# A change to a kernel

A Trainium2 kernel in Tile for eight cores. Each change is traced through the code before it is run; then its result is given, and at the end why.

## The inputs

From the reference program:

~~~python
D_MODEL = 2048
BATCH = 1
SEQ = 512
DEPTH = 1
CTX_LEN = 256
GRID_W = 64
MIX_W = D_MODEL
HY_W = MIX_W // 2
HY_HEADS = 8
S5_W = MIX_W - HY_W
S5_GROUP = 16
S5_GROUPS = S5_W // S5_GROUP
S5_STATE = 64
HY_ORDER = 2
HY_BANDS = 16
HY_EMB = 1 + 2 * HY_BANDS
HY_FFN = 64
HY_DECAY_TARGET = 1e-2
HY_DECAY_FAST = 0.3
HY_DECAY_SLOW = 1.5
SHORT_K = 3
D_FF = -(-8 * D_MODEL // (3 * 256)) * 256
EPS = 1e-6
kernel_name = 'hymba_style_hyena_s5_dit_block'
_first_inputs = setup_float32
_narrow_inputs = setup_float32
~~~

## The kernel

This version passes the check below. Parts that the changes do not touch are left out, as marked.

~~~python
import math
import numpy as np
import ml_dtypes
from concourse import mybir
import concourse.bass as bass
F32 = mybir.dt.float32
BF = mybir.dt.bfloat16
AF = mybir.ActivationFunctionType
ALU = mybir.AluOpType
ALL = ("core_a", "core_b", "hbm")
GROUPS = [list(range(8))]
EPS = 1e-6
MAGIC = 12582912.0
# ... lines 14 to 38 left out
def _tables():
# ... lines 40 to 44 left out
    dft = np.stack([pk(np.cos(sym)), pk(np.sin(sym))], 1)
    fil = np.stack([pk(np.cos(lag)), pk(np.sin(lag))], 1)
# ... lines 47 to 53 left out
    cf = np.zeros((128, 128 + 128 + 128 + 4 + 96), np.float32)
# ... lines 55 to 64 left out
MUL, ADD, SUB = ALU.mult, ALU.add, ALU.subtract
# ... lines 66 to 68 left out
def _body(tc, ins, outs):
    nc = tc.nc
    V, S, G, T, Y = nc.vector, nc.scalar, nc.gpsimd, nc.tensor, nc.sync
    dft_np, fil_np, z_np, cf_np, cb_np = _tables()
    kscr = nc.dram_tensor("kscr", [16, 8, 240], BF)
    dft_d = nc.inline_tensor(dft_np, name="dft_tab")
    fil_d = nc.inline_tensor(fil_np, name="fil_tab")
    z_d = nc.inline_tensor(z_np, name="z_tab")
    cf_d = nc.inline_tensor(cf_np, name="cf_tab")
    cb_d = nc.inline_tensor(cb_np, name="cb_tab")
    def mm(out, lhsT, rhs, start=True, stop=True):
        return T.matmul(out, lhsT, rhs, start=start, stop=stop, skip_group_check=True)
    def tt(eng, out, a, b, op):
        return eng.tensor_tensor(out, a, b, op)
    def ts(eng, out, a, s1, op0, s2=None, op1=None):
        if op1 is None:
            return eng.tensor_scalar(out, a, s1, None, op0)
        return eng.tensor_scalar(out, a, s1, s2, op0, op1)
    def stt(out, a, s, b, op0, op1, **k):
        return V.scalar_tensor_tensor(out, a, s, b, op0, op1, **k)
    def after(dma, prereq):
        tc.add_manual_dep(dma.ins, prereq.ins.name,
# ... lines 91 to 94 left out
    per = es.enter_context(tc.sbuf_pool(name="per", bufs=1))
    ps = es.enter_context(tc.psum_pool(name="ps", bufs=8))
    midc = tc.sbuf_pool(name="mid", bufs=1, side="left")
    mid = midc.__enter__()
    early = tc.sbuf_pool(name="early", bufs=1, side="right")
    ep = early.__enter__()
    def bank(shape=(128, 512), dt=F32, name="b", long=False):
        return ps.tile(list(shape), dt, name=name, tag="psl" if long else "ps", bufs=2 if long else 6)
    halfc = per.tile([128, 16], F32, name="halfc")
    V.memset(halfc[:], -0.5)
    pid = Y.partition_id()
    xx = mid.tile([96, 2, 2048], BF, name="xx", tag="big")
    S.dma_start(out=xx[0:64, 0, :], in_=ins["x"][0])
    S.dma_start(out=xx[64:96, 0, :], in_=ins["ctx"][0])
    cw = ep.tile([32, 128], BF, name="cw")
    S.dma_start(out=cw[0:16, :], in_=ins["c"][0].rearrange("(k p) -> k p", p=128))
    S.dma_start(out=cw[16:32, :], in_=ins["c_ctx"][:].rearrange("(k p) -> k p", p=128))
    cb = per.tile([128, 144], BF, name="cb")
    S.dma_start(out=cb[:], in_=cb_d[:, :])
    warm = per.tile([128, 1], F32, name="warm")
    S.activation(warm[:], halfc[:, 0:1], AF.Exp)
    identb = cb[:, 0:128]
    eye16 = cb[0:16, 128:144]
# ... lines 118 to 120 left out
        G.dma_start(out=sp4[:, q], in_=ins[nm][0].rearrange("d (p h) s -> p d (h s)", h=2))
    G.dma_start(out=ld4[:], in_=ins["s5_log_dt"][0].rearrange("d (p h) -> p d h", h=2))
# ... lines 123 to 126 left out
    G.dma_start(out=dcb[:].rearrange("p (a c) -> p a c", c=128),
                in_=ins["hy_decay"][0].rearrange("o d c -> (o d) c").unsqueeze(0).broadcast_to([128, 4, 128]))
    G.dma_start(out=zt_[:], in_=z_d[:, :])
    cf = per.tile([128, 484], F32, name="cf")
    G.dma_start(out=cf[:, 0:100], in_=cf_d[:, 0:100])
    identf = cf[:, 100:228]
    blk1 = cf[:, 228:356]
    sel8 = cf[0:8, 356:484]
    tneg = cf[:, 0:4]
    iot = cf[:, 4:100]
    ada = ins["ada_w"][0].rearrange("(k p) c -> p k c", p=128)
    adab = per.tile([1, 6, 256], BF, name="adab")
    adt = {}
    def load_ada(m):
        adt[m] = ep.tile([128, 16, 256], BF, name="ada", tag="ada", bufs=2)
        for hf in range(2):
            Y.dma_start(out=adt[m][:, hf * 8:(hf + 1) * 8], in_=ada[:, hf * 8:(hf + 1) * 8, bass.ds(pid * 256 + m * 2048, 256)])
    Y.dma_start(out=adab[:], in_=ins["ada_b"][0:1, :].rearrange("o (m c) -> o m c", m=6)[:, :, bass.ds(pid * 256, 256)])
    load_ada(0)
    load_ada(1)
    wi = ep.tile([128, 4, 16, 128], BF, name="wi")
    wv = ins["w_in"][0].rearrange("(k p) (a c) -> p a k c", p=128, a=4)
    def load_wi(a):
        return Y.dma_start(out=wi[:, a], in_=wv[:, a, :, bass.ds(pid * 128, 128)])
    Bm = mid.tile([128, 2, 8, 16], BF, name="Bm")
    Cn = mid.tile([128, 2, 2, 64], BF, name="Cn", tag="yg")
    for q, nm in enumerate(("s5_b_re", "s5_b_im")):
        Y.dma_start(out=Bm[:, q].rearrange("p (d r) c -> p d r c", d=2),
                    in_=ins[nm][0].rearrange("d g s c -> d (g s) c").rearrange("d (r x) c -> x d r c", x=128))
    for q, nm in enumerate(("s5_c_re", "s5_c_im")):
        Y.dma_start(out=Cn[:, :, q, :], in_=ins[nm][0].rearrange("d g c s -> d (g c) s").rearrange("d x s -> x d s"))
    pw = ep.tile([32, 128], BF, name="pw")
    Y.dma_start(out=pw[0:16, :], in_=ins["norm1_g"][0].rearrange("(k p) -> k p", p=128))
    Y.dma_start(out=pw[16:32, :], in_=ins["norm2_g"][0].rearrange("(k p) -> k p", p=128))
    load_wi(0)
    Et = mid.tile([128, 8, 240], BF, name="Et")
    def Em(a, x):
        return Et[:, a, (7 - x) * 16:(7 - x) * 16 + 128]
    ones = per.tile([128, 128], BF, name="ones")
    V.memset(ones[:], 1.0)
    mine3 = per.tile([128, 14], F32, name="mine3")
# ... lines 168 to 172 left out
    S.activation(xx[:, 1, 0:1024], xx[:, 0, 0:1024], AF.Square, accum_out=ssx[:, 0:1])
    stt(xx[:, 1, 1024:2048], xx[:, 0, 1024:2048], 1.0, xx[:, 0, 1024:2048], MUL, MUL, accum_out=ssx[:, 1:2])
    ts(V, ssx[:, 1:2], ssx[:, 1:2], 1.0 / 2048, MUL, EPS, ADD)
    stt(ssx[:, 2:3], ssx[:, 0:1], 1.0 / 2048, ssx[:, 1:2], MUL, ADD)
    G.tensor_tensor(ssx[:, 3:4], ssx[:, 2:3], halfc[0:96, 0:1], ALU.pow)
    G.dma_start(out=w12[0:33, 0:64], in_=ins["hy_w1"][0])
    G.dma_start(out=w12[:, 64:128], in_=ins["hy_w2"][0])
    G.dma_start(out=mv4[0:1, :], in_=ins["hy_b1"][0:1, :])
    G.dma_start(out=mv4[1:2, :], in_=ins["hy_b2"][0:1, :])
    G.dma_start(out=mv4[2:4, :], in_=ins["hy_sin_freq"][0])
    G.memset(Et[:], 0.0)
    G.tensor_copy(Et[:, :, 112:128], identb.rearrange("p (a c) -> p a c", c=16))
# ... lines 185 to 187 left out
    T.transpose(cps[:], cw[:], identb[0:32, 0:32])
    cth = ep.tile([128, 32], F32, name="cth")
    S.activation(cth[:], cps[:], AF.Tanh, scale=0.5)
    V.tensor_copy(sp4[:, 2].rearrange("p d (h s) -> p (d h) s", h=2),
                  ld4[:].rearrange("p d h -> p (d h)").unsqueeze(2).broadcast_to([4, 4, 64]))
    stt(cth[:], cth[:], 1.0, cps[:], ADD, MUL)
    cs = per.tile([128, 16, 2], BF, name="cs")
    lps = bank((128, 3, 2, 4), BF, "lps")
    for q in range(3):
        for d in range(2):
            T.transpose(lps[:, q, d, :], sp4[:, q, d, :], identb[0:4, 0:4])
    P3 = mid.tile([128, 3, 8], F32, name="P3")
    ts(V, cs[:], cth[:].rearrange("p (x k) -> p k x", x=2), 0.5, MUL)
# ... lines 201 to 203 left out
    def ada_group(psum, col, m, ct, n):
        for k in range(16):
            mm(psum[:, col, 0:n], adt[m][:, k, ct * 128:(ct + 1) * 128], cs[:, k, 0:n], start=(k == 0), stop=False)
        mm(psum[:, col, 0:n], adab[0:1, m, ct * 128:(ct + 1) * 128], ones[0:1, 0:n], start=False, stop=True)
    sc = mid.tile([128, 32, 8], F32, name="sc")
    slot = [0]
# ... lines 210 to 214 left out
    er, f1, f2, f3, f4, den, fr, fi, e2, f8, k8, php = [nt() for _ in range(12)]
    TWO_PI_S = 6.2831845
# ... lines 217 to 220 left out
    S.activation(th, x_, AF.Tanh, scale=0.5)
    decall = mid.tile([128, 4, 4, 128], BF, name="decall")
    for t in range(4):
        S.activation(decall[:, t].rearrange("p a c -> p (a c)"), dab[:], AF.Exp, scale=tneg[:, t:t + 1])
    tt(V, y_, li, dt_, MUL)
    tt(V, den, f1, f2, ADD)
    ts(V, uy, y_, INV2PI, MUL)
    V.reciprocal(den, den)
    ts(V, ky, uy, MAGIC, ADD, MAGIC, SUB)
    ts(V, om, th, -1.0, MUL, 1.0, ADD)
    tt(V, fy, uy, ky, SUB)
    V.reciprocal(om, om)
    for hf in range(2):
        ts(V, xx[:, 1, hf * 1024:(hf + 1) * 1024], xx[:, 0, hf * 1024:(hf + 1) * 1024], ssx[:, 3:4], MUL)
    ts(V, f8, fy, 8.0, MUL)
    stt(ex, th, 1.0, om, ADD, MUL)
    stt(em, th, 2.0, om, MUL, MUL)
    ts(V, k8, f8, MAGIC, ADD, MAGIC, SUB)
    tt(V, e2, ex, ex, MUL)
    tt(V, php, f8, k8, SUB)
    tt(V, e2, e2, e2, MUL)
    S.activation(s1, fy, AF.Sin, scale=TWO_PI_S)
    S.activation(sh, fy, AF.Sin, scale=TWO_PI_S / 2)
    for hf in range(2):
        tp = bank((128, 8, 96), BF, "tp")
        for k in range(8):
            T.transpose(tp[:, k, :], xs[:, (hf * 8 + k) * 128:(hf * 8 + k + 1) * 128], identb[0:96, 0:96])
        (V.tensor_copy if hf == 0 else S.copy)(xm[:, hf * 8:(hf + 1) * 8, :], tp[:, :, 0:64])
        S.copy(cm[:, hf * 8:(hf + 1) * 8, :], tp[:, :, 64:96])
    aps = bank((128, 4, 2), F32, "aps", long=True)
    for m in range(2):
        for ct in range(2):
            ada_group(aps, m * 2 + ct, m, ct, 2)
# ... lines 254 to 256 left out
    ts(V, cy, sh2, -2.0, MUL, 1.0, ADD)
# ... lines 258 to 262 left out
    stt(er, sh2, -2.0, er, MUL, ADD)
    cm1 = mid.tile([128, 4, 8], F32, name="cm1")
    cm2 = mid.tile([128, 4, 8], F32, name="cm2")
    cm3 = mid.tile([128, 4, 8], F32, name="cm3")
    cm4 = mid.tile([128, 4, 8], F32, name="cm4")
    def cpow(lo, n, base):
        br = PRt[:, 0, base:base + 1, :].broadcast_to([128, n, 8])
        bi = PRt[:, 1, base:base + 1, :].broadcast_to([128, n, 8])
        ar, ai = PRt[:, 0, 1:1 + n, :], PRt[:, 1, 1:1 + n, :]
        tt(V, cm1[:, 0:n], ar, br, MUL)
        tt(V, cm2[:, 0:n], ai, bi, MUL)
        tt(V, cm3[:, 0:n], ar, bi, MUL)
# ... lines 275 to 280 stand in the diff
    cpow(3, 2, 2)
# ... lines 282 to 289 stand in the diff
    wf = mid.tile([64, 128], F32, name="wf")
    mf = mid.tile([64, 6], F32, name="mf")
    ev1 = per.tile([128, 8, 8], F32, name="ev1")
    xall = ep.tile([128, 2, 8, 8, 64], BF, name="xall")
    call = per.tile([128, 8, 16, 32], BF, name="call", tag="c8")
    with tc.collective(replica_groups=GROUPS, shared_outs=[xall[:], ev1[:], call[:]], sems=4) as cc:
        cc.remote_dma_broadcast_einops(ev1[:], mine1[:], remote_sem=cc.sems[2], repeat="R p f -> S p R f")
        cc.remote_dma_broadcast_einops(xall[:, 0].rearrange("p r k t -> p r (k t)"), xm[:, 0:8].rearrange("p k t -> p (k t)"), remote_sem=cc.sems[0], repeat="R p f -> S p R f")
        cc.remote_dma_broadcast_einops(xall[:, 1].rearrange("p r k t -> p r (k t)"), xm[:, 8:16].rearrange("p k t -> p (k t)"), remote_sem=cc.sems[1], repeat="R p f -> S p R f")
        cc.remote_dma_broadcast_einops(call[:].rearrange("p r k t -> p r (k t)"), cm[:].rearrange("p k t -> p (k t)"), remote_sem=cc.sems[3], repeat="R p f -> S p R f")
        G.tensor_copy(rho[:], e2.unsqueeze(2).broadcast_to([128, 8, 96]))
        G.memset(rho[:, :, 0:1], 0.0)
        G.tensor_copy(wf[0:33, 0:64], w12[0:33, 0:64])
        G.tensor_copy(wf[:, 64:128], w12[:, 64:128])
        cc.wait_inc(cc.sems[2], 16, acquire=[ev1[:]])
        cc.wait_inc(cc.sems[0], 16, acquire=[xall[:, 0]])
        cc.wait_inc(cc.sems[1], 16, acquire=[xall[:, 1]])
        cc.wait_inc(cc.sems[3], 16, acquire=[call[:]])
    Bbh = mid.tile([128, 2, 8, 16], BF, name="Bbh")
# ... lines 309 to 314 stand in the diff
            src = PRt[:, q, :, d * 4:(d + 1) * 4].rearrange("p n r -> p r n")
            if d == 1:
                src = src[:, :, ::-1]
            S.copy(PX[:, q, d * 4:(d + 1) * 4], src.unsqueeze(3).broadcast_to([128, 4, 9, 16]))
    mvp = bank((64, 4), BF, "mvp")
    T.transpose(mvp[:], mv4[:], identb[0:4, 0:4])
    V.tensor_copy(mf[:, 0:2], mvp[:, 0:2])
    ts(V, mf[:, 2:4], mvp[:, 2:4], INV2PI, MUL)
    tt(V, bt[:, 0], Bm[:, 0], frb, MUL)
    tt(V, mf[:, 4:6], mf[:, 0:2], mf[:, 2:4], MUL)
    tt(V, bt[:, 1], Bm[:, 1], fib, MUL)
    tt(V, bt[:, 2], Bm[:, 1], frb, MUL)
    tt(V, bt[:, 3], Bm[:, 0], fib, MUL)
    tt(V, Bbh[:, 0], bt[:, 0], bt[:, 1], SUB)
    tt(V, Bbh[:, 1], bt[:, 2], bt[:, 3], ADD)
    hu = mid.tile([64, 512], F32, name="hu", tag="hu")
    hk = mid.tile([64, 512], F32, name="hk", tag="hk")
    h1 = mid.tile([64, 512], F32, name="h1", tag="dab")
    h2b = mid.tile([64, 512], BF, name="h2b")
    def flayer_a(l):
        hp = bank((64, 512), F32, "hp")
        if l == 0:
            mm(hp[:], wf[0:33, 0:64], zt_[:])
        else:
            mm(hp[:], wf[:, 64:128], h1[:])
        S.activation(hu[:], hp[:], AF.Identity, bias=mf[:, 4 + l:5 + l], scale=mf[:, 2 + l:3 + l])
    def flayer_b(l):
# ... lines 342 to 351 stand in the diff
    tmp4 = mid.tile([128, 4, 4, 9, 16], BF, name="tmp4", tag="t4")
    def wi_tab(d):
        lo = d
        pr, pi = PX[:, 0, d * 4:d * 4 + 4, lo:lo + 8, :], PX[:, 1, d * 4:d * 4 + 4, lo:lo + 8, :]
        br = Bbh[:, 0, d * 4:d * 4 + 4].unsqueeze(2).broadcast_to([128, 4, 8, 16])
        bi = Bbh[:, 1, d * 4:d * 4 + 4].unsqueeze(2).broadcast_to([128, 4, 8, 16])
        tm = [tmp4[:, i, :, 0:8, :] for i in range(4)]
        tt(V, tm[0], pr, br, MUL)
        tt(V, tm[1], pi, bi, MUL)
        tt(V, tm[2], pr, bi, MUL)
        tt(V, tm[3], pi, br, MUL)
        tt(V, WI[:, d * 4:d * 4 + 4, 0], tm[0], tm[1], SUB)
        tt(V, WI[:, d * 4:d * 4 + 4, 1], tm[2], tm[3], ADD)
    def co_tab(d):
        pr, pi = PX[:, 0, d * 4:d * 4 + 4], PX[:, 1, d * 4:d * 4 + 4]
# ... lines 367 to 390 stand in the diff
    mSb = per.tile([128, 2, 16], BF, name="mSb")
    for x_ in range(2):
        mA_w = stt(mA[:, x_, :].rearrange("p (r c) -> p r c", c=2), ev1v[:, 1, x_], 1.0,
                   ng[:, 0, :].rearrange("p (r c) -> p r c", c=2), ADD, MUL)
    for x_ in range(2):
        V.tensor_copy(mS[:, x_, :].rearrange("p (r c) -> p r c", c=2), ev1v[:, 0, x_])
    V.tensor_copy(mSb[:], mS[:])
    xk = lambda k: xall[:, k // 8, :, k % 8, :]
    wc = mid.tile([128, 16, 128], BF, name="wc", tag="fil")
    wx = mid.tile([128, 16, 128], BF, name="wx", tag="big")
    bcp = bank((128, 2), F32, "bcp", long=True)
    bcol = per.tile([128, 2], F32, name="bcol")
# ... lines 403 to 414 stand in the diff
    sm6 = mid.tile([2, 3, 128], BF, name="sm6")
    dbc = mid.tile([16, 8, 16], BF, name="dbc")
    w3 = mid.tile([64, 4, 128], BF, name="w3")
    cvt = mid.tile([3, 4, 128], BF, name="cvt")
    dft = mid.tile([128, 2, 4, 512], BF, name="dft")
    glw = per.tile([128, 8, 2, 128], BF, name="glw")
    glv = ins["s5_glu_w"][0].rearrange("(k p) (a c) -> p k a c", p=128, a=2)
# ... lines 422 to 437 stand in the diff
        for i in range(8):
            dp, q = hf * 4 + i // 2, i % 2
            T.transpose(wp[:, i, :], WI[:, dp, q].rearrange("p j c -> p (j c)"), identb)
        S.copy(WT[:, hf * 4:(hf + 1) * 4].rearrange("p a q s -> p (a q) s"), wp[:])
    psu = bank(name="psu")
    psc = bank((128, 256), F32, "psc")
# ... lines 444 to 474 stand in the diff
    for hf in range(2):
        pu_ = bank((128, 4, 96), F32, "pu_")
        for g4 in range(4):
            for j in range(8):
                mm(pu_[:, g4, :], Em(hf * 4 + g4, 7 - j), uv[:, j, :], start=(j == 0), stop=(j == 7))
        gs = slice(hf * 4, hf * 4 + 4)
# ... lines 481 to 486 stand in the diff
            mm(pp[:], wi[:, a + 1, k, :], xk(k), start=(k == 0), stop=(k == 15))
        return pp
    AB = mid.tile([128, 2, 4, 2, 128], BF, name="AB")
    hmt = []
    hps = []
    for t in range(4):
        hp = bank((128, 4, 128), F32, "hp3")
        mm(hp[:].rearrange("p a c -> p (a c)"), h2b[:, t * 128:(t + 1) * 128], w3[:].rearrange("p a c -> p (a c)"))
        hps.append(hp)
    for t in range(4):
        hp = hps[t]
        hm = mid.tile([128, 2, 2, 128], BF, name="hm", tag="hm", bufs=2)
        tt(V, hm[:].rearrange("p o d c -> p (o d c)"), hp[:].rearrange("p a c -> p (a c)"), decall[:, t].rearrange("p a c -> p (a c)"), MUL)
        if t == 0:
            V.memset(hm[0:1, :, 1, :], 0.0)
        habs = mid.tile([128, 2, 2, 128], BF, name="habs", tag="habs", bufs=4)
        S.activation(habs[:].rearrange("p o d c -> p (o d c)"), hm[:].rearrange("p o d c -> p (o d c)"), AF.Abs)
# ... lines 504 to 513 stand in the diff
    sps6 = bank((128, 3, 2), BF, "sps6")
    for i in range(3):
        T.transpose(sps6[:, i, :], sm6[:, i, :], identb[0:2, 0:2])
    cv = per.tile([128, 4, 3], F32, name="cv")
    S.copy(cv[:], cps2[:, :, 0:3])
    smv = per.tile([128, 3, 2], F32, name="smv")
    S.copy(smv[:].rearrange("p a b -> p (a b)"), sps6[:].rearrange("p a b -> p (a b)"))
    hb = per.tile([128, 2], F32, name="hb")
    S.mul(hb[:], smv[:, 1, :], 0.5)
    Ss = mid.tile([128, 2, 8, 96], BF, name="Ss", tag="Ss")
    def smat(d):
        for rr in range(2):
            sps_ = bank((128, 2, 2, 96), F32, "sps_")
            for r2 in range(2):
                r = rr * 2 + r2
                dp = d * 4 + r
                for h in range(2):
                    src = (U if d == 0 else UR)[:, 2 * r + h, :]
                    for q in range(2):
                        mm(sps_[h * 64:(h + 1) * 64, q, r2, :], WT[:, dp, q, h * 64:(h + 1) * 64], src)
            S.copy(Ss[:, :, d * 4 + rr * 2:d * 4 + rr * 2 + 2, :], sps_[:])
    hsb = {}
    def conv_a(a, pp):
        acc = mid.tile([128, 8, 64], F32, name="hs%d" % a)
        pv = pp[:].rearrange("p (r w) -> p r w", w=64)
        S.activation(acc[:], pv, AF.Identity, bias=cv[:, 3, a:a + 1], scale=cv[:, 1, a:a + 1])
        hsb[a] = (acc, pv)
    def conv_b(a):
        acc, pv = hsb[a]
        stt(acc[:, :, 1:64], pv[:, :, 0:63], cv[:, 0, a:a + 1], acc[:, :, 1:64], MUL, ADD)
        stt(acc[:, :, 0:63], pv[:, :, 1:64], cv[:, 2, a:a + 1], acc[:, :, 0:63], MUL, ADD)
        return acc[:].rearrange("p r w -> p (r w)")
    smat(0)
    conv_a(0, pv0)
# ... lines 548 to 561 stand in the diff
            kp = bank((16, 2, 15, 16), F32, "kp")
            for r2 in range(2):
                r = rr * 2 + r2
                for d in range(2):
# ... lines 566 to 587 stand in the diff
    Y.dma_start(out=xres[:], in_=ins["x"][0].rearrange("t d -> (t d)").rearrange("(t p f) -> p t f", t=4, p=128))
    load_ada(4)
    Y.dma_start(out=fg8[:], in_=ins["final_g"][:].rearrange("(q f) -> q f", q=8))
    zz = mid.tile([128, 2, 2, 8, 96], BF, name="zz", tag="big")
    z1, z2 = zz[:, 0], zz[:, 1]
    for d in range(2):
        ds_ = slice(d * 4, d * 4 + 4)
        cosv, sinv = csn[:, 0, ds_], csn[:, 1, ds_]
        tt(V, z1[:, 0, ds_], Ss[:, 0, ds_], cosv, MUL)
        tt(V, z2[:, 0, ds_], Ss[:, 1, ds_], sinv, MUL)
        tt(V, z1[:, 1, ds_], Ss[:, 1, ds_], cosv, MUL)
# ... lines 599 to 627 stand in the diff
    d1, d2 = Ss[:, 0, :, 0:64], Ss[:, 1, :, 0:64]
    d3, d4 = z1[:, 0, :, 0:64], z1[:, 1, :, 0:64]
    tt(V, d1, zr, ca, MUL)
    tt(V, d2, zi, sa, MUL)
    tt(V, d3, zr, sa, MUL)
    tt(V, d4, zi, ca, MUL)
    for d in range(2):
        ds_ = slice(d * 4, d * 4 + 4)
        o0 = XX[:, 0, ds_, :] if d == 0 else XX[:, 0, ds_, ::-1]
# ... lines 637 to 681 stand in the diff
    inv2 = mid.tile([128, 2], F32, name="inv2")
    tt(V, inv2[:], iv[:, :, 0], iv[:, :, 1], ADD)
    ts(V, inv2[:], inv2[:], EPS, ADD, 512.0, MUL)
    inv2_w = V.reciprocal(inv2[:], inv2[:])
    def hypoint(o, Ub):
        Yb = mid.tile([128, 2, 4, 128], BF, name="Yb", tag="Yb")
        mt = mid.tile([128, 4, 4, 128], BF, name="mt", tag="t4")
        m = [mt[:, i] for i in range(4)]
        tt(V, m[0], Ub[:, 0], H[:, 0, :, o, :], MUL)
        tt(V, m[1], Ub[:, 1], H[:, 1, :, o, :], MUL)
        tt(V, Yb[:, 0], m[0], m[1], SUB)
        tt(V, m[2], Ub[:, 0], H[:, 1, :, o, :], MUL)
        tt(V, m[3], Ub[:, 1], H[:, 0, :, o, :], MUL)
        tt(V, Yb[:, 1], m[2], m[3], ADD)
        return Yb
    def hyinv(Yb):
        yp = bank(name="yp")
        for q in range(2):
            for k in range(4):
                mm(yp[:], Yb[:, q, k, :], dft[:, q, k, :], start=(k == 0 and q == 0), stop=(k == 3 and q == 1))
        return yp
# ... lines 703 to 729 stand in the diff
    ysq = mid.tile([128, 2, 512], BF, name="ysq", tag="Yb")
    prm = lambda a: a.rearrange("p (t r i) -> p r t i", t=4, r=8)
    nat = lambda a: a.rearrange("p (r t i) -> p r t i", t=4, r=8)
    tg = mid.tile([128, 512], F32, name="tg", tag="hb2", bufs=2)
    S.activation(tg[:], pgb[:], AF.Tanh, bias=hb[:, 1:2], scale=0.5)
    zn = mid.tile([128, 512], F32, name="zn2", tag="hk")
    stt(zn[:], yp[:], inv2[:, 1:2], bz1[:], MUL, ADD)
    tt(V, zn[:], zn[:], x2f, MUL)
    S.activation(prm(ysq[:, 1]), nat(zn[:]), AF.Square)
    ts(V, prm(ybr[:, 1]), nat(zn[:]), smv[:, 2, 1:2], MUL)
    ya = mid.tile([128, 512], F32, name="ya", tag="hu")
    ts(V, ya[:], pga[:], 0.5, MUL, hb[:, 0:1], ADD)
    stt(ya[:], tg[:], 1.0, ya[:], ADD, MUL)
    S.activation(prm(ysq[:, 0]), nat(ya[:]), AF.Square)
    ts(V, prm(ybr[:, 0]), nat(ya[:]), smv[:, 2, 0:1], MUL)
    for ct in range(2):
        ada_group(aps2, 4 + ct, 4, ct, 1)
    S.copy(mine3[:, 8:14], aps2[:].rearrange("p a b -> p (a b)"))
    pss = bank((128, 2, 4), F32, "pss")
    for b in (1, 0):
        for t in range(4):
            mm(pss[:, b, t:t + 1], ysq[:, b, t * 128:(t + 1) * 128], ones[:, 0:1])
    m3w = V.tensor_copy(mine3[:, 0:8], pss[:].rearrange("p a b -> p (a b)"))
    ev3 = per.tile([128, 8, 14], F32, name="ev3")
    with tc.collective(replica_groups=GROUPS, shared_outs=[ev3[:]], sems=1) as cc:
        cc.remote_dma_broadcast_einops(ev3[:], mine3[:], remote_sem=cc.sems[0], repeat="R p f -> S p R f")
        cc.wait_inc(cc.sems[0], 16, acquire=[ev3[:]])
    ev2 = ev3[:, :, 8:14]
    early.__exit__(None, None, None)
    late = es.enter_context(tc.sbuf_pool(name="late", bufs=1, side="right", reuse_waits="tile"))
    GUb = late.tile([128, 16, 640], BF, name="GUb")
    GUa = late.tile([128, 16, 768], BF, name="GUa")
    gv = ins["ffn_w_gate"][0].rearrange("(k p) c -> p k c", p=128)
    uvw = ins["ffn_w_up"][0].rearrange("(k p) c -> p k c", p=128)
    for hf in range(2):
        ks = slice(hf * 8, hf * 8 + 8)
        d_ = Y.dma_start(out=GUa[:, ks, 0:384], in_=gv[:, ks, 0:384])
        if hf == 0:
            after(d_, inv2_w)
        Y.dma_start(out=GUa[:, ks, 384:768], in_=uvw[:, ks, 0:384])
    midc.__exit__(None, None, None)
    tail = es.enter_context(tc.sbuf_pool(name="tail", bufs=1, side="left", reuse_waits="tile"))
# ... lines 772 to 775 left out
    def wout_mm(t, cb_):
        p5 = bank(name="p5")
        mm(p5[:], ybr[:, 0, t * 128:(t + 1) * 128], wo[:, 0, cb_ * 512:(cb_ + 1) * 512])
        phy = bank(name="phy")
        mm(phy[:], ybr[:, 1, t * 128:(t + 1) * 128], wo[:, 1, cb_ * 512:(cb_ + 1) * 512])
# ... lines 781 to 783 left out
    ss3 = per.tile([128, 2, 4], F32, name="ss3")
    rb = per.tile([128, 2, 4], F32, name="rb")
    V.tensor_reduce(ss3[:].rearrange("p b t -> p (b t)"), ev3[:, :, 0:8].rearrange("p r k -> p k r"), mybir.AxisListType.X, ADD)
    ts(V, ss3[:], ss3[:], 1.0 / 1024, MUL, EPS, ADD)
    for t in range(4):
        G.tensor_tensor(rb[:, :, t], ss3[:, :, t], halfc[:, 0:2], ALU.pow)
# ... lines 790 to 795 left out
    def gate_1(col):
# ... lines 797 to 799 left out
        for ct in range(2):
            T.transpose(gtp[:, ct, :], gcol[:, ct, :], identf)
        gst = tail.tile([8, 256], F32, name="gst", tag="gst")
        S.copy(gst[:], gtp[:].rearrange("p c f -> p (c f)"))
        return gst
    def gate_2(i, gst):
        gbp = bank((128, 256), F32, "gbp", long=True)
        mm(gbp[:], sel8, gst[:])
# ... lines 808 to 810 left out
    r2 = tail.tile([128, 4], F32, name="r2")
# ... lines 812 to 822 left out
    with tc.collective(replica_groups=GROUPS, shared_outs=[rs1[:], h2e[:]], sems=8) as cc:
        def send1(t):
            cc.remote_dma_broadcast_einops(rs1[:, t], part[t][:], remote_sem=cc.sems[t], rearrange="R (S i) (q f) -> S (i q) R f", sizes={"i": 16, "q": 8})
        def send2(t):
            cc.remote_dma_broadcast_einops(h2e[:, t].rearrange("p r k i -> p r (k i)"), h2T[:, t].rearrange("p q h i -> p (q h i)"), remote_sem=cc.sems[4 + t], repeat="R p f -> S p R f")
        def u(t, cb_):
# ... lines 829 to 831 left out
            tm = tail.tile([128, 512], F32, name="tm", tag="tm", bufs=3)
            S.mul(tm[:], phy[:], rb[:, 1, t:t + 1])
            stt(part[t][:, cb_ * 512:(cb_ + 1) * 512], p5[:], rb[:, 0, t:t + 1], tm[:], MUL, ADD)
        rps = {}
        def red(t):
            cc.wait_inc(cc.sems[t], 16, acquire=[rs1[:, t]])
            rp = bank((128, 260), F32, "rp", long=True)
            for r in range(8):
                mm(rp[:, 0:256], identb, rs1[:, t, r, :], start=(r == 0), stop=(r == 7))
# ... lines 841 to 843 left out
        def sq(t):
            jk = tail.tile([128, 256], F32, name="jk", tag="jk", bufs=2)
            S.activation(jk[:], x1[:, t, :], AF.Square, accum_out=ss1[:, t:t + 1])
        def nrm(t):
            mm(rps[t][:, 256:257], blk1, ss1[:, t:t + 1])
            ts(V, r20[:, t:t + 1], rps[t][:, 256:257], 1.0 / 2048, MUL, EPS, ADD)
            G.tensor_tensor(r2[:, t:t + 1], r20[:, t:t + 1], halfc[:, 0:1], ALU.pow)
        def tr(t):
            ts(V, xn2[:, t, :], x1[:, t, :], r2[:, t:t + 1], MUL)
            hfp = bank((128, 2, 16, 8), BF, "hfp", long=True)
            for hf in range(2):
                T.transpose(hfp[:, hf].rearrange("p i q -> p (i q)"), xn2[:, t, hf * 128:(hf + 1) * 128], identb)
            return hfp
        def md(t, hfp):
            hm2 = tail.tile([128, 8, 2, 16], F32, name="hm2", tag="hm2", bufs=2)
            tt(V, hm2[:], hfp[:].rearrange("p h i q -> p q h i"), A2[:].unsqueeze(3).broadcast_to([128, 8, 2, 16]), MUL)
            return tt(V, h2T[:, t], hm2[:], S2[:].unsqueeze(3).broadcast_to([128, 8, 2, 16]), ADD)
        def guq(t, ms):
            for m in ms:
                if m not in first:
                    first[m] = bank(name="gu")
                for k in range(16):
                    mm(first[m][:, t * 128:(t + 1) * 128], gw(m, k), h2e[:, t, :, k, :], start=(k == 0), stop=(k == 15))
# ... lines 867 to 905 left out
        cc.wait_inc(cc.sems[4], 16, acquire=[h2e[:, 0]])
# ... lines 907 to 918 left out
        for t in range(1, 4):
            cc.wait_inc(cc.sems[4 + t], 16, acquire=[h2e[:, t]])
# ... lines 921 to 925 left out
        Y.dma_start(out=GUb[:, ks, 320:384], in_=uvw[:, ks, 640:704])
        Y.dma_start(out=GUb[:, ks, 384:640], in_=uvw[:, ks, 384:640])
# ... lines 928 to 932 left out
    Y.dma_start(out=WD[:, 0:5, :], in_=ins["ffn_w_down"][0, 0:640, :].rearrange("(k p) d -> p k d", p=128))
    Y.dma_start(out=WD[0:64, 5, :], in_=ins["ffn_w_down"][0, 640:704, :])
    Y.dma_start(out=adt[5][:], in_=ada[:, :, bass.ds(pid * 256 + 5 * 2048, 256)])
# ... lines 936 to 966 left out
    with tc.collective(replica_groups=GROUPS, shared_outs=[rs2[:], fin[:], ev5[:]], sems=9) as cc:
        cc.remote_dma_broadcast_einops(ev5[:], mine5[:], remote_sem=cc.sems[8], repeat="R p f -> S p R f")
        cc.wait_inc(cc.sems[8], 16, acquire=[ev5[:]])
# ... lines 970 to 986 left out
        def dn(t, cb_):
# ... lines 988 to 996 left out
            if cb_ == 3:
                cc.remote_dma_broadcast_einops(rs2[:, t], p2s[t][:], remote_sem=cc.sems[t], rearrange="R (S i) (q f) -> S (i q) R f", sizes={"i": 16, "q": 8})
        st = {}
        def ra(t):
            cc.wait_inc(cc.sems[t], 16, acquire=[rs2[:, t]])
# ... lines 1002 to 1010 left out
        def rb_(t):
# ... lines 1012 to 1019 left out
            cc.remote_dma_broadcast_einops(fin[:, t], fm[:], remote_sem=cc.sems[4 + t], repeat="R p f -> S p R f")
        def fin_out(t):
            cc.wait_inc(cc.sems[4 + t], 16, acquire=[fin[:, t]])
# ... lines 1023 to 1039 left out
~~~

## The check

Each version is built for the chip and then run in the instruction-level simulator with its race detector on. The run must end, and the outputs must be finite and agree with the reference within bounds. A version can fail by a data race, a semaphore race, a deadlock, NaN or inf, wrong values, a read of memory that it has not written, or a refusal by the build. The simulator fills memory that was never written with NaN and refuses most reads of bytes that still belong to an earlier tile. Tile gives a tile its slot at its first write; tiles of one tag take their slots in the order in which the code first writes them, while other ready work may be reordered; a deadlock over slots is found when the kernel is built.

## Change 1, to the kernel above

~~~diff
--- before.py
+++ after.py
@@ -275,6 +275,10 @@
         tt(V, cm4[:, 0:n], ai, br, MUL)
         tt(V, PRt[:, 0, lo:lo + n, :], cm1[:, 0:n], cm2[:, 0:n], SUB)
         tt(V, PRt[:, 1, lo:lo + n, :], cm3[:, 0:n], cm4[:, 0:n], ADD)
+    gps = bank((128, 32), BF, "gps")
+    T.transpose(gps[:], pw[:], identb[0:32, 0:32])
+    mine1 = per.tile([128, 8], F32, name="mine1")
+    mine1_w = V.tensor_copy(mine1[:], aps[:].rearrange("p a b -> p (a b)"))
     cpow(2, 1, 1)
     tt(V, f1, er, lr, MUL)
     tt(V, f4, er, li, MUL)
@@ -282,8 +286,6 @@
     tt(V, f1, f1, f2, ADD)
     tt(V, f3, f3, f4, SUB)
     cpow(5, 4, 4)
-    mine1 = per.tile([128, 8], F32, name="mine1")
-    mine1_w = V.tensor_copy(mine1[:], aps[:].rearrange("p a b -> p (a b)"))
     tt(V, fr, f1, den, MUL)
     tt(V, fi, f3, den, MUL)
     rho = mid.tile([128, 8, 96], F32, name="rho")
@@ -309,6 +311,8 @@
     bt = mid.tile([128, 4, 8, 16], F32, name="bt", tag="bt")
     frb = fr.unsqueeze(2).broadcast_to([128, 8, 16])
     fib = fi.unsqueeze(2).broadcast_to([128, 8, 16])
+    ng = per.tile([128, 2, 16], F32, name="ng")
+    S.copy(ng[:].rearrange("p a k -> p (a k)"), gps[:])
     PX = mid.tile([128, 2, 8, 9, 16], BF, name="PX", tag="w4b")
     for d in range(2):
         for q in range(2):
@@ -342,10 +346,10 @@
         ts(V, hk[:], hu[:], MAGIC, ADD, MAGIC, SUB)
         tt(V, hu[:], hu[:], hk[:], SUB)
         S.activation((h1 if l == 0 else h2b)[:], hu[:], AF.Sin, scale=TWO_PI_S)
-    flayer_a(0)
     Cd = mid.tile([128, 2, 2, 2, 64], BF, name="Cd")
     for u in range(2):
         S.copy(Cd[:, :, :, u, :], Cn[:])
+    flayer_a(0)
     WI = mid.tile([128, 8, 2, 8, 16], BF, name="WI", tag="w4a")
     CO = mid.tile([128, 2, 2, 4, 9, 16], BF, name="CO")
     CT = mid.tile([128, 2, 2, 4, 16], BF, name="CT")
@@ -367,24 +371,18 @@
         cr = CT[:, d, 0].unsqueeze(2).broadcast_to([128, 4, 9, 16])
         ci = CT[:, d, 1].unsqueeze(2).broadcast_to([128, 4, 9, 16])
         tm = [tmp4[:, i] for i in range(4)]
-        tt(V, tm[0], pr, cr, MUL)
-        tt(V, tm[1], pi, ci, MUL)
-        tt(V, tm[2], pr, ci, MUL)
-        tt(V, tm[3], pi, cr, MUL)
-        tt(V, CO[:, 0, d], tm[0], tm[1], ADD)
-        tt(V, CO[:, 1, d], tm[2], tm[3], SUB)
+        tt(G, tm[0], pr, cr, MUL)
+        tt(G, tm[1], pi, ci, MUL)
+        tt(G, tm[2], pr, ci, MUL)
+        tt(G, tm[3], pi, cr, MUL)
+        tt(G, CO[:, 0, d], tm[0], tm[1], ADD)
+        tt(G, CO[:, 1, d], tm[2], tm[3], SUB)
     an = mid.tile([128, 2, 8, 96], F32, name="an", tag="Ss")
     csn = mid.tile([128, 2, 8, 96], BF, name="csn")
     f2d = lambda a: a.rearrange("p a b -> p (a b)")
-    wi_tab(0)
-    gps = bank((128, 32), BF, "gps")
-    T.transpose(gps[:], pw[:], identb[0:32, 0:32])
-    ng = per.tile([128, 2, 16], F32, name="ng")
-    S.copy(ng[:].rearrange("p a k -> p (a k)"), gps[:])
-    ctp = bank((128, 4, 128), BF, "ctp")
-    for d in range(2):
-        for q in range(2):
-            T.transpose(ctp[:, d * 2 + q, :], Cd[:, d, q].rearrange("p u s -> p (u s)"), identb)
+    tt(G, an[:, 0], php.unsqueeze(2).broadcast_to([128, 8, 96]), iot.unsqueeze(1).broadcast_to([128, 8, 96]), MUL)
+    ts(G, f2d(an[:, 1]), f2d(an[:, 0]), MAGIC, ADD, MAGIC, SUB)
+    tt(G, an[:, 0], an[:, 0], an[:, 1], SUB)
     ev1v = ev1[:].rearrange("p r (m c x) -> p m x r c", m=2, c=2)
     mA = per.tile([128, 2, 16], F32, name="mA")
     mS = per.tile([128, 2, 16], F32, name="mS")
@@ -403,12 +401,17 @@
     for x_ in range(2):
         for k in range(16):
             mm(bcp[:, x_:x_ + 1], wi[:, 0, k, :], mSb[:, x_, k:k + 1], start=(k == 0), stop=(k == 15))
+    ctp = bank((128, 4, 128), BF, "ctp")
+    for d in range(2):
+        for q in range(2):
+            T.transpose(ctp[:, d * 2 + q, :], Cd[:, d, q].rearrange("p u s -> p (u s)"), identb)
+    for k in range(16):
+        ts(V, wx[:, k, :], wi[:, 0, k, :], mA[:, 0, k:k + 1], MUL)
+    wi_tab(0)
     for k in range(16):
         S.mul(wc[:, k, :], wi[:, 0, k, :], mA[:, 1, k:k + 1])
         if k == 5:
             flayer_b(0)
-    for k in range(16):
-        ts(V, wx[:, k, :], wi[:, 0, k, :], mA[:, 0, k:k + 1], MUL)
     V.tensor_copy(bcol[:], bcp[:])
     d_wi1 = load_wi(1)
     after(d_wi1, mA_w)
@@ -422,16 +425,15 @@
     wo = per.tile([128, 2, 2048], BF, name="wo")
     xres = per.tile([128, 4, 256], BF, name="xres")
     fg8 = per.tile([8, 256], BF, name="fg8")
+    Y.dma_start(out=w3[:], in_=ins["hy_w3"][0].rearrange("k (a c) -> k a c", a=4)[:, :, bass.ds(pid * 128, 128)])
+    Y.dma_start(out=dft[:], in_=dft_d[:, :, :, :])
     Y.dma_start(out=dbc[:].rearrange("p g c -> p (g c)"), in_=ins["s5_d"][0:1].rearrange("o g c -> o (g c)").broadcast_to([16, 128]))
     Y.dma_start(out=cvt[:, 0:3, :], in_=ins["conv_w"][0].rearrange("t (s c) -> s t c", s=3)[:, :, bass.ds(pid * 128, 128)])
     Y.dma_start(out=cvt[:, 3, :], in_=ins["conv_b"][0].rearrange("(s c) -> s c", s=3)[:, bass.ds(pid * 128, 128)])
-    Y.dma_start(out=w3[:], in_=ins["hy_w3"][0].rearrange("k (a c) -> k a c", a=4)[:, :, bass.ds(pid * 128, 128)])
     Y.dma_start(out=sm6[:, 0, :], in_=ins["hy_bias"][0])
     Y.dma_start(out=sm6[:, 1, :], in_=ins["s5_glu_b"][0].rearrange("(a c) -> a c", a=2)[:, bass.ds(pid * 128, 128)])
     Y.dma_start(out=sm6[0:1, 2, :], in_=ins["branch_g_s5"][0:1, :])
     Y.dma_start(out=sm6[1:2, 2, :], in_=ins["branch_g_hy"][0:1, :])
-    Y.dma_start(out=dft[:], in_=dft_d[:, :, :, :])
-    load_wi(2)
     WT = mid.tile([128, 8, 2, 128], BF, name="WT")
     def wt_half(hf):
         wp = bank((128, 8, 128), BF, "wp")
@@ -444,31 +446,32 @@
     uT = mid.tile([128, 768], BF, name="uT")
     for k in range(16):
         mm(psu[:], wx[:, k, :], xk(k), start=(k == 0), stop=(k == 15))
+    wi_tab(1)
     flayer_a(1)
-    wi_tab(1)
-    tt(V, an[:, 0], php.unsqueeze(2).broadcast_to([128, 8, 96]), iot.unsqueeze(1).broadcast_to([128, 8, 96]), MUL)
-    ts(V, f2d(an[:, 1]), f2d(an[:, 0]), MAGIC, ADD, MAGIC, SUB)
-    tt(V, an[:, 0], an[:, 0], an[:, 1], SUB)
+    wt_half(0)
+    S.activation(uT[:, 256:768], psu[:], AF.Identity, bias=bcol[:, 0:1])
+    for k in range(16):
+        mm(psc[:], wc[:, k, :], call[:, :, k, :], start=(k == 0), stop=(k == 15))
+    wt_half(1)
+    S.activation(uT[:, 0:256], psc[:], AF.Identity, bias=bcol[:, 1:2])
     flayer_b(1)
-    S.activation(uT[:, 256:768], psu[:], AF.Identity, bias=bcol[:, 0:1])
+    for k in range(16):
+        ts(V, xk(k), xk(k), mA[:, 0, k:k + 1], MUL, mS[:, 0, k:k + 1], ADD)
     for h in range(2):
         hs = slice(h * 64, (h + 1) * 64)
         cv_ = ctp[hs].rearrange("p (d q) (r h c) -> p d q r h c", d=2, h=2, c=16)
         S.copy(CT[hs, :, 0], cv_[:, :, 0, :, h, :])
         S.mul(CT[hs, :, 1], cv_[:, :, 1, :, h, :], -1.0)
-    for k in range(16):
-        if k % 5 == 4:
-            S.activation(xk(k), xk(k), AF.Identity, bias=mS[:, 0, k:k + 1], scale=mA[:, 0, k:k + 1])
-        else:
-            ts(V, xk(k), xk(k), mA[:, 0, k:k + 1], MUL, mS[:, 0, k:k + 1], ADD)
-    for k in range(16):
-        mm(psc[:], wc[:, k, :], call[:, :, k, :], start=(k == 0), stop=(k == 15))
-    S.activation(uT[:, 0:256], psc[:], AF.Identity, bias=bcol[:, 1:2])
-    wt_half(0)
-    wt_half(1)
-    S.activation(csn[:, 1], an[:, 0], AF.Sin, scale=TWO_PI_S)
-    S.activation(an[:, 1], an[:, 0], AF.Sin, scale=TWO_PI_S / 2)
-    S.activation(an[:, 1], an[:, 1], AF.Square)
+    co_tab(0)
+    co_tab(1)
+    fil = mid.tile([128, 2, 4, 512], BF, name="fil", tag="fil")
+    Y.dma_start(out=fil[:], in_=fil_d[:, :, :, :])
+    load_wi(2)
+    load_wi(3)
+    Y.dma_start(out=cf[:, 100:484], in_=cf_d[:, 100:484])
+    for a in range(2):
+        Y.dma_start(out=glw[:, :, a, :], in_=glv[:, :, a, bass.ds(pid * 128, 128)])
+    load_ada(2)
     U = mid.tile([128, 8, 96], BF, name="U")
     UR = mid.tile([128, 8, 96], BF, name="UR")
     uv = uT[:].rearrange("p (c j) -> p j c", j=8)
@@ -481,6 +484,9 @@
         S.copy(U[:, gs], pu_[:])
         V.tensor_copy(UR[:, gs, 0:32], U[:, gs, 0:32][:, :, ::-1])
         V.tensor_copy(UR[:, gs, 32:96], U[:, gs, 32:96][:, :, ::-1])
+    S.activation(csn[:, 1], an[:, 0], AF.Sin, scale=TWO_PI_S)
+    S.activation(an[:, 1], an[:, 0], AF.Sin, scale=TWO_PI_S / 2)
+    S.activation(an[:, 1], an[:, 1], AF.Square)
     def pmat(a):
         pp = bank(name="pp")
         for k in range(16):
@@ -504,10 +510,10 @@
         tt(V, AB[:, 0, t], hm[:, :, 0, :], hm[:, :, 1, :], ADD)
         tt(V, AB[:, 1, t], hm[:, :, 0, :], hm[:, :, 1, :], SUB)
         hmt.append(habs)
+    D16 = mid.tile([16, 8, 16], BF, name="D16")
+    tt(V, D16[:], dbc[:], eye16.unsqueeze(1).broadcast_to([16, 8, 16]), MUL)
+    ts(V, csn[:, 0], an[:, 1], -2.0, MUL, 1.0, ADD)
     pv0 = pmat(0)
-    co_tab(0)
-    ts(V, csn[:, 0], an[:, 1], -2.0, MUL, 1.0, ADD)
-    co_tab(1)
     cps2 = bank((128, 4, 4), BF, "cps2")
     for i in range(4):
         T.transpose(cps2[:, i, 0:3], cvt[:, i, :], identb[0:3, 0:3])
@@ -548,14 +554,23 @@
     smat(1)
     warm2 = per.tile([128, 1], F32, name="warm2")
     S.activation(warm2[:], halfc[:, 0:1], AF.Gelu_apprx_tanh)
-    D16 = mid.tile([16, 8, 16], F32, name="D16")
-    tt(V, D16[:], dbc[:], eye16.unsqueeze(1).broadcast_to([16, 8, 16]), MUL)
     vf = conv_b(0)
     zb0 = mid.tile([128, 512], BF, name="zb", tag="zb", bufs=2)
     S.copy(zb0[:], vf)
+    H = mid.tile([128, 2, 4, 2, 128], BF, name="H", tag="w4a")
+    def hspec(q, kk):
+        hp = bank((128, 2, 256), F32, "hpf")
+        for k2 in range(2):
+            k = kk * 2 + k2
+            for t in range(4):
+                mm(hp[:, k2, :], fil[:, q, t, k * 128:(k + 1) * 128], AB[:, q, t].rearrange("p o c -> p (o c)"),
+                   start=(t == 0), stop=(t == 3))
+        S.copy(H[:, q, kk * 2:kk * 2 + 2].rearrange("p k o c -> p k (o c)"), hp[:])
+    for q in range(2):
+        for kk in range(2):
+            hspec(q, kk)
     K16 = mid.tile([16, 8, 15, 16], BF, name="K16", tag="t4")
     K16v = K16[:].rearrange("p (r h) l c -> p h r l c", h=2)
-    D16v = D16[:].rearrange("p (r h) c -> p h r c", h=2)
     for h in range(2):
         hs = slice(h * 64, (h + 1) * 64)
         for rr in range(2):
@@ -566,22 +581,30 @@
                     for q in range(2):
                         dst = kp[:, r2, 7:15, :] if d == 0 else kp[:, r2, 0:8, :]
                         sl = CO[hs, q, d, r, 0:8, :] if d == 0 else CO[hs, q, d, r, 1:9, :]
-                        mm(dst, Bbh[hs, q, d * 4 + r, :], sl, start=(d == 0 and q == 0), stop=(d == 1 and q == 1))
-            tt(V, kp[:, :, 7, :], kp[:, :, 7, :], D16v[:, h, rr * 2:rr * 2 + 2, :], ADD)
+                        mm(dst, Bbh[hs, q, d * 4 + r, :], sl, start=(d == 0 and q == 0), stop=False)
+                mm(kp[:, r2, 7, :], D16[:, 2 * r + h, :], eye16, start=False, stop=True)
             S.copy(K16v[:, h, rr * 2:rr * 2 + 2], kp[:])
+    def spectrum(zb):
+        tp = bank((128, 4, 128), BF, "tpz")
+        for t in range(4):
+            T.transpose(tp[:, t, :], zb[:, t * 128:(t + 1) * 128], identb)
+        zt = mid.tile([128, 4, 128], BF, name="zt", tag="zt", bufs=2)
+        S.copy(zt[:], tp[:])
+        Ub = mid.tile([128, 2, 4, 128], BF, name="Ub", tag="bt")
+        for q in range(2):
+            up = bank((128, 4, 128), F32, "up")
+            for k in range(4):
+                for t in range(4):
+                    mm(up[:, k, :], dft[:, q, t, k * 128:(k + 1) * 128], zt[:, t, :], start=(t == 0), stop=(t == 3))
+            S.copy(Ub[:, q], up[:])
+        return Ub
+    Ub0 = spectrum(zb0)
     p1 = pmat(1)
     conv_a(1, p1)
     KL = mid.tile([128, 8, 128], BF, name="KL")
-    fil = mid.tile([128, 2, 4, 512], BF, name="fil", tag="fil")
-    Y.dma_start(out=fil[:], in_=fil_d[:, :, :, :])
-    load_wi(3)
-    Y.dma_start(out=cf[:, 100:484], in_=cf_d[:, 100:484])
     Y.dma_start(out=kscr[:, :, :], in_=K16[:].rearrange("p g l c -> p g (l c)"))
-    for a in range(2):
-        Y.dma_start(out=glw[:, :, a, :], in_=glv[:, :, a, bass.ds(pid * 128, 128)])
     for j in range(8):
         Y.dma_start(out=KL[j * 16:(j + 1) * 16], in_=kscr[:, :, j * 16:j * 16 + 128])
-    load_ada(2)
     load_ada(3)
     for a in range(2):
         Y.dma_start(out=wo[:, a, :], in_=ins["w_out"][0, bass.ds(pid * 128 + a * 1024, 128), :])
@@ -599,29 +622,13 @@
         tt(V, z2[:, 1, ds_], Ss[:, 0, ds_], sinv, MUL)
         tt(V, z1[:, 0, ds_], z1[:, 0, ds_], z2[:, 0, ds_], ADD)
         tt(V, z1[:, 1, ds_], z1[:, 1, ds_], z2[:, 1, ds_], SUB)
-    def spectrum(zb):
-        tp = bank((128, 4, 128), BF, "tpz")
-        for t in range(4):
-            T.transpose(tp[:, t, :], zb[:, t * 128:(t + 1) * 128], identb)
-        zt = mid.tile([128, 4, 128], BF, name="zt", tag="zt", bufs=2)
-        S.copy(zt[:], tp[:])
-        Ub = mid.tile([128, 2, 4, 128], BF, name="Ub", tag="bt")
-        for q in range(2):
-            up = bank((128, 4, 128), F32, "up")
-            for k in range(4):
-                for t in range(4):
-                    mm(up[:, k, :], dft[:, q, t, k * 128:(k + 1) * 128], zt[:, t, :], start=(t == 0), stop=(t == 3))
-            S.copy(Ub[:, q], up[:])
-        return Ub
     for q in range(2):
         V.tensor_tensor_scan(f2d(z2[:, q]), f2d(rho[:]), f2d(z1[:, q]), 0.0, MUL, ADD)
-    Ub0 = spectrum(zb0)
     pab = bank((128, 2, 2), F32, "pab", long=True)
     for t in range(4):
         for o in range(2):
             for d in range(2):
                 mm(pab[:, o, d:d + 1], hmt[t][:, o, d, :], ones[:, 0:1], start=(t == 0 and o == 0 and d == 0), stop=(t == 3))
-    x1f = conv_b(1)
     XX = mid.tile([128, 2, 8, 64], BF, name="XX")
     ca, sa = csn[:, 0, :, 31:95], csn[:, 1, :, 31:95]
     zr, zi = z2[:, 0, :, 31:95], z2[:, 1, :, 31:95]
@@ -637,45 +644,6 @@
         o1 = XX[:, 1, ds_, :] if d == 0 else XX[:, 1, ds_, ::-1]
         tt(V, o0, d1[:, ds_], d2[:, ds_], SUB)
         tt(V, o1, d3[:, ds_], d4[:, ds_], ADD)
-    H = mid.tile([128, 2, 4, 2, 128], BF, name="H", tag="w4a")
-    def hspec(q, kk):
-        hp = bank((128, 2, 256), F32, "hpf")
-        for k2 in range(2):
-            k = kk * 2 + k2
-            for t in range(4):
-                mm(hp[:, k2, :], fil[:, q, t, k * 128:(k + 1) * 128], AB[:, q, t].rearrange("p o c -> p (o c)"),
-                   start=(t == 0), stop=(t == 3))
-        S.copy(H[:, q, kk * 2:kk * 2 + 2].rearrange("p k o c -> p k (o c)"), hp[:])
-    hspec(0, 0)
-    hspec(0, 1)
-    yg = mid.tile([128, 8, 64], BF, name="yg", tag="yg")
-    pys = []
-    for h in range(2):
-        py = bank((128, 4, 64), F32, "py")
-        for r in range(4):
-            mm(py[:, r, :], KL[:, 2 * r + h, :], U[:, 2 * r + h, 32:96], start=(r == 0), stop=False)
-        pys.append(py)
-    for h in range(2):
-        hs = slice(h * 64, (h + 1) * 64)
-        py = pys[h]
-        for r in range(4):
-            for d in range(2):
-                for q in range(2):
-                    w = CO[hs, q, d, r, 1:9, :] if d == 0 else CO[hs, q, d, r, 0:8, :]
-                    mm(py[:, r, :], w.rearrange("p a c -> p (a c)"), XX[hs, q, d * 4 + r, :], start=False, stop=(d == 1 and q == 1))
-        S.activation(yg[:].rearrange("p (r h) c -> p h r c", h=2)[:, h], py[:], AF.Gelu_apprx_tanh)
-    hspec(1, 0)
-    pT = bank((128, 8, 64), F32, "pT")
-    for t in range(8):
-        for g in range(8):
-            mm(pT[:, t, :], Em(t, g), yg[:, g, :], start=(g == 0), stop=(g == 7))
-    yT = per.tile([128, 512], BF, name="yT")
-    yT_w = V.tensor_copy(yT[:].rearrange("p (c t) -> p t c", t=8), pT[:])
-    evy = per.tile([128, 8, 512], BF, name="evy", tag="c8")
-    with tc.collective(replica_groups=GROUPS, shared_outs=[evy[:]], sems=1) as cc:
-        cc.remote_dma_broadcast_einops(evy[:], yT[:], remote_sem=cc.sems[0], repeat="R p f -> S p R f")
-        cc.wait_inc(cc.sems[0], 16, acquire=[evy[:]])
-    hspec(1, 1)
     inv = mid.tile([128, 4], F32, name="inv")
     V.tensor_copy(inv[:], pab[:].rearrange("p o d -> p (o d)"))
     iv = inv[:].rearrange("p (o d) -> p o d", d=2)
@@ -703,27 +671,54 @@
     bz = mid.tile([128, 512], F32, name="bz", tag="hb2", bufs=2)
     S.mul(bz[:], vf, smv[:, 0, 0:1])
     Yb = hypoint(0, Ub0)
+    x1f = conv_b(1)
+    yg = mid.tile([128, 8, 64], BF, name="yg", tag="yg")
+    pys = []
+    for h in range(2):
+        py = bank((128, 4, 64), F32, "py")
+        for r in range(4):
+            mm(py[:, r, :], KL[:, 2 * r + h, :], U[:, 2 * r + h, 32:96], start=(r == 0), stop=False)
+        pys.append(py)
+    for h in range(2):
+        hs = slice(h * 64, (h + 1) * 64)
+        py = pys[h]
+        for r in range(4):
+            for d in range(2):
+                for q in range(2):
+                    w = CO[hs, q, d, r, 1:9, :] if d == 0 else CO[hs, q, d, r, 0:8, :]
+                    mm(py[:, r, :], w.rearrange("p a c -> p (a c)"), XX[hs, q, d * 4 + r, :], start=False, stop=(d == 1 and q == 1))
+        S.activation(yg[:].rearrange("p (r h) c -> p h r c", h=2)[:, h], py[:], AF.Gelu_apprx_tanh)
+    yp = hyinv(Yb)
+    pT = bank((128, 8, 64), F32, "pT")
+    for t in range(8):
+        for g in range(8):
+            mm(pT[:, t, :], Em(t, g), yg[:, g, :], start=(g == 0), stop=(g == 7))
+    zn = mid.tile([128, 512], F32, name="zn", tag="hb2", bufs=2)
+    stt(zn[:], yp[:], inv2[:, 0:1], bz[:], MUL, ADD)
+    zb1 = mid.tile([128, 512], BF, name="zb", tag="zb", bufs=2)
+    tt(V, zb1[:], zn[:], x1f, MUL)
+    yT = per.tile([128, 512], BF, name="yT")
+    yT_w = V.tensor_copy(yT[:].rearrange("p (c t) -> p t c", t=8), pT[:])
+    evy = per.tile([128, 8, 512], BF, name="evy", tag="c8")
+    with tc.collective(replica_groups=GROUPS, shared_outs=[evy[:]], sems=1) as cc:
+        cc.remote_dma_broadcast_einops(evy[:], yT[:], remote_sem=cc.sems[0], repeat="R p f -> S p R f")
+        cc.wait_inc(cc.sems[0], 16, acquire=[evy[:]])
+    Ub1 = spectrum(zb1)
     p2_ = pmat(2)
     conv_a(2, p2_)
-    yp = hyinv(Yb)
+    bz1 = mid.tile([128, 512], F32, name="bz", tag="hb2", bufs=2)
+    S.mul(bz1[:], zb1[:], smv[:, 0, 1:2])
+    Yb = hypoint(1, Ub1)
+    x2f = conv_b(2)
     aps2 = bank((128, 6, 1), F32, "aps2", long=True)
     for m in range(2, 4):
         for ct in range(2):
             ada_group(aps2, (m - 2) * 2 + ct, m, ct, 1)
-    zn = mid.tile([128, 512], F32, name="zn", tag="hb2", bufs=2)
-    stt(zn[:], yp[:], inv2[:, 0:1], bz[:], MUL, ADD)
-    zb1 = mid.tile([128, 512], BF, name="zb", tag="zb", bufs=2)
-    tt(V, zb1[:], zn[:], x1f, MUL)
-    Ub1 = spectrum(zb1)
-    x2f = conv_b(2)
-    bz1 = mid.tile([128, 512], F32, name="bz", tag="hb2", bufs=2)
-    S.mul(bz1[:], zb1[:], smv[:, 0, 1:2])
-    Yb = hypoint(1, Ub1)
     pga = bank(name="pga")
     pgb = bank(name="pgb")
+    yp = hyinv(Yb)
     for k in range(8):
         mm(pgb[:], glw[:, k, 1, :], evy[:, k, :], start=(k == 0), stop=(k == 7))
-    yp = hyinv(Yb)
     for k in range(8):
         mm(pga[:], glw[:, k, 0, :], evy[:, k, :], start=(k == 0), stop=(k == 7))
     ybr = per.tile([128, 2, 512], BF, name="ybr")
~~~

### Trace

1. The diff, hunk by hunk.
 - Hunks 1-2: `gps` (tag "ps"), its transpose, `mine1` and its copy move up.
 - Hunk 3: `ng` and its copy from `gps` come after the first collective.
 - Hunk 4: `flayer_a(0)` moves below the `Cd` copies.
 - Hunk 5: `co_tab` and the three `an` instructions go from V to G; `wi_tab(0)` and `ctp` move.
 - Hunk 6: the `wx` scaling precedes the `wc` loop.
 - Hunks 7-8: the Y loads are reordered; `fil`, `load_wi(2)`, `load_wi(3)`, `cf`, `glw` and `load_ada(2)` follow the `psc` matmuls; `xk` scaling is all on V; `co_tab` runs earlier.
 - Hunks 9-10: the `csn` activations move; `D16` becomes bf16 and is made earlier.
 - Hunk 11: `H`/`hspec` come before `K16`; the V add into `kp` becomes a matmul of `D16` by `eye16`; `spectrum` moves up.
 - Hunks 12-15: `conv_b(1)`, `py`, `pT`, the `evy` collective, `Ub1` and `aps2` are reordered.

2. `gps` early. Does it hold a "ps" slot too long? In first-write order the tag gives gps, mvp, hp (layer 0), ctp, psu, hp (layer 1), wp. The seventh, `wp` of `wt_half(0)`, takes the slot of `gps`, read by `S.copy(ng...)` far ahead on ScalarE. `psc` follows `mvp`, whose two V reads are done; the second `wp` follows `hp` of layer 0. The `CT` copies, the last reads of `ctp`, stand in the code before the first `pu_`. No cycle. `ng` is written before its first reader, `mA_w = stt(...)`.

3. `an` and `co_tab` on G. Does any operand lie in PSUM? `php`, `iot`, `an`, `PX`, `CT`, `tmp4` and `CO` are all SBUF tiles; `CT` is copied from `ctp` by ScalarE, so G never touches PSUM. `CT` is written in the loop just above `co_tab(0)`. `tmp4` is shared with `wi_tab(1)` on V, and Tile places the waits between them. Successive G instructions work on the same partitions, so the warning of the Trainium skill's GPSIMD page about reading another core's partitions does not apply.

4. `wx`, `wc` and `xk`. `psu` uses `wx` against raw `xall`; `psu` and its matmuls stand before `ts(V, xk(k), xk(k), ...)`, so it reads unscaled values. `pmat` comes later and reads scaled ones. `psc` reads `call`, not `xall`. The values hold.

5. `fil` shares tag "fil" with `wc`, bufs 1. Its DMA now stands after the `psc` loop, the last reader of `wc`, so the slot can be freed with nothing behind it on Y being needed by `psc`. `load_ada(2)` takes the slot of `adt[0]`, read by the early `aps` groups. `load_ada(4)` waits for the m=2 groups of `aps2`. Does PE need something queued behind that on Y before those groups? Work ahead of them needs `KL`, `glw`, `wi`, `fil` and `dft`, all queued earlier on Y. No cycle among the printed lines.

6. SBUF tags.
 - "w4a": `WI` is last read by `wt_half(1)`, before `H` is written.
 - "t4": `tmp4` ends with `co_tab(1)`, then `K16`, then `mt`.
 - "bt": `bt` ends in the `Bbh` sums; `Ub0` follows, and `Ub1` is written after `hypoint(0, Ub0)`.
 - "Yb": the second `hypoint` follows the first `hyinv`.
 - "Ss": `an` is last read by `ts(V, csn[:, 0], an[:, 1], ...)`, before `smat(0)`.
 - "hb2": the order bz, zn, bz1, tg is unchanged.
 Each closes.

7. PSUM after `kp`. `p1` is held until `conv_b(1)`; while it is held only passing banks are allocated. Then `py` twice, `yp` and `pT` make four live. `p2_` is held until `conv_b(2)`; then `pga`, `pgb` and `yp` follow. Six slots suffice. The "psl" order is aps, bcp, pab, aps2, with `aps` and `bcp` read long before.

8. `D16` values. `D16[p,g,c]` is `dbc` times the identity, so each product is a bf16 value or zero, exact. `D16[:, 2 * r + h, :]` matches the old view `"p (r h) c -> p h r c"` at r = rr*2+r2. The slice transposed times `eye16` is the diagonal. Both operands are bf16 in SBUF on partitions 0-15. The shape [16,16] matches `kp[:, r2, 7, :]`.

9. Accumulation bits in `kp`. For r2=0, the start matmul (d=0, q=0) clears the bank's bits in quadrant 0 and writes lags 7-14; q=1 adds. For d=1, lags 0-6 have clear bits and are overwritten, then added to; lag 7 adds. The new matmul with `start=False` adds at lag 7. For r2=1 the start clears bits again, but the r2=0 group is already finished and data stay. Is the missing `stop=True` on lags 0-6 harmful? The PSUM page says `last_mm` has no observable effect. Arithmetically right.

10. Which rows of the array feed `kp`? Is the new matmul's row tile compatible with its neighbours on PE?
 - For h=0, `Bbh[hs, ...]` and `CO[hs, ...]` occupy partitions 0-63; `D16` and `eye16` occupy 0-15, inside those rows. The row groups overlap.
 - For h=1, hs = 64:128. The four matmuls per r2 use rows 64-127. Then `mm(kp[:, r2, 7, :], D16[:, 2 * r + h, :], eye16, start=False, stop=True)` uses rows 0-15, row strip 0. The row groups are disjoint.
 - The output is the same bank, partitions 0-15, quadrant 0, and even the same lag-7 columns that (d=1, q=1) just wrote.

11. Does anything order them? Both are TensorE instructions, so no semaphore wait comes from Tile between them. The Trainium skill's PSUM page states that different row tiles may not access one PSUM bank at the same time, that software must synchronise them, and that measured cases of two row tiles of one tiling mode gave PSUM_COLLISION or silently wrong sums. Its TensorE page adds that matmuls in distinct row groups overlap, starting about 4 ns apart. Tile gives TensorE pairs queue order only, and two row tiles in one bank are its stated exception. The measured collisions were within one tiling mode, while here K=64 and K=16 may count as different modes; the skill does not say that differing modes drain the array, so nothing closes the suspicion.

12. Is it repeated? For h=1, rr=0: r2=0 runs rows 64-127 four times, then rows 0-15; r2=1 begins at rows 64-127 again into the same bank, so the hazard stands on both sides of the `D16` matmul of r2=0 and ahead of that of r2=1. rr=1 repeats it. The removed `tt(V, kp[:, :, 7, :], ...)` did this add from VectorE, behind a semaphore wait, so `kp` had only one row tile per bank.

13. Does other printed code pair disjoint row strips in one bank? `ada_group` pairs K=128 with K=1 at row 0, which overlap. `py` pairs full-height `KL` with `CO[hs]`, which overlap, and each h has its own bank. `smat` varies the column half with full K. The new pairing in `kp` is the only one of its kind here.

14. Weighing. Slots, values, first writes and operand legality close. The one fault left is in `kp` for h=1: two unordered TensorE writes from disjoint row tiles to the same bank and quadrant. It arises on every schedule, since PE issues them back to back. The forecast is a PSUM bank conflict reported as a race; the doubt is the differing tile heights.

Verdict before the run: it fails with a data race (chance of passing: 29 in 100).

### Result

The version passed the check.

## Why change 1 passed

A near version deadlocked:

~~~text
concourse.bass_interp.DeadlockException: Deadlock detected!
Tile Ss_784 (needed by I-794, InstTensorCopy from kernel.py::539) is waiting for a slot of tag 'Ss' (without tag= or offset=, a tile's tag is its name) of pool 'mid' (bufs=1); all of that tag's slots are held by an_412.
Tile hpf_845 (needed by I-846, InstMatmult from kernel.py::80) is waiting for a slot of tag 'ps' of pool 'ps' (bufs=6); all of that tag's slots are held by hpf_835, pp_752, sps__785, sps__795, sps__807, sps__817.
If the tiles on a line above must be live at the same time, raise bufs= for their tag or give some of them another tag.
[cut]
~~~

From that version to this one:

~~~diff
--- before.py
+++ after.py
@@ -513,4 +513,5 @@
     D16 = mid.tile([16, 8, 16], BF, name="D16")
     tt(V, D16[:], dbc[:], eye16.unsqueeze(1).broadcast_to([16, 8, 16]), MUL)
+    ts(V, csn[:, 0], an[:, 1], -2.0, MUL, 1.0, ADD)
     pv0 = pmat(0)
     cps2 = bank((128, 4, 4), BF, "cps2")
@@ -555,5 +556,4 @@
     S.activation(warm2[:], halfc[:, 0:1], AF.Gelu_apprx_tanh)
     vf = conv_b(0)
-    ts(V, csn[:, 0], an[:, 1], -2.0, MUL, 1.0, ADD)
     zb0 = mid.tile([128, 512], BF, name="zb", tag="zb", bufs=2)
     S.copy(zb0[:], vf)
~~~

The riskiest place is the single slot of tag "Ss" (bufs=1): `an` holds it until its last read, and `S.copy(Ss[:, :, ...], sps_[:])` in `smat` needs it. The passing version puts `ts(V, csn[:, 0], an[:, 1], -2.0, MUL, 1.0, ADD)` right after the `D16` product. It then needs only the Square on ScalarE, and stands before `smat(0)`.

The near version had that line after `vf = conv_b(0)`. `conv_b(0)` reads `acc`, which `conv_a(0, pv0)` writes on ScalarE, and `conv_a(0, pv0)` stands behind the copies of `smat(0)`. So `Ss` waits for `an`, `an` for the `ts`, the `ts` stands behind `conv_b(0)` on VectorE, and that waits for ScalarE behind the `Ss` copy. The message names the first link: `Ss_784`, needed by I-794, waits on `an_412`.

The second line fits the cycle: four `sps_` tiles wait for the `Ss` copies, `pp_752` (`pv0`, the only `pp` bank made before the `sps_` tiles) waits for `conv_b(0)`, and `hpf_835` takes the sixth slot, so `hpf_845` has none. The message does not name the `ts`. Every other access to `an` stands before `smat(0)`, though, and this one line is all that differs from the version that passed, so the `ts` in its place behind `conv_b(0)` is the read that kept `an` alive. The deciding rule, that a slot is free only after its tile's last use, here a read, comes from the message and the code.

On a chip. No chip run of this version is shown, and a pass in the simulator leaves that open.

The trace in hindsight. Step 14 went wrong, and the verdict with it. It took `mm(kp[:, r2, 7, :], D16[:, 2 * r + h, :], eye16, start=False, stop=True)` after rows 64-127 as a conflict "on every schedule". For two TensorE writes the PSUM page bars different row tiles from one bank at the same time, but it gives measured collisions only for row tiles of one tiling mode. Step 11 rightly left open whether K=64 and K=16 are different modes, and step 12 only shows where that hazard would recur; step 14 counted the open question as a fault. Nor did anything printed show that the check reports two TensorE writes from one queue; it reported none. Whether silicon is safe here is not run and stays open.

Step 6 did find the real risk and closed it with the right line, but in one clause, without asking what would happen if that `ts` stood behind `conv_b(0)`. Step 7 counted PSUM only after `kp`. It skipped the stretch from `pv0` through the four `sps_` tiles to `hspec`, where the near version ran out of the six "ps" slots. Two slips did not matter: step 1 puts the `D16` matmul and the move of `spectrum` in hunk 11, but they are in hunk 12; and step 5 lists `glw` as needed ahead of the `aps2` groups, but its readers `pgb` and `pga` stand after them.

To carry over. When a reorder touches a tile whose single-slot tag another tile reuses, check that its last reader does not stand, on its engine, behind work that needs the next tile's writer to finish. A hazard measured for row tiles of one tiling mode is an open question for other modes, not a certain failure.
